# A change to a kernel

A Trainium2 kernel in raw Bass. Each change is traced through the code before it is run; then its result is given, and at the end why.

## The inputs

From the reference program:

~~~python
D_MODEL = 1024
BATCH = 1
SEQ = 256
DEPTH = 2
GRID_W = 64
CTX_LEN = 256
M_HEADS = 4
M_DQK = 128
M_DV = 256
M_CHUNK = 64
M_QK = M_HEADS * M_DQK
M_V = M_HEADS * M_DV
M_GATES = 2 * 2 * M_HEADS
A_HEADS = 8
A_KV_HEADS = 2
A_GROUP = A_HEADS // A_KV_HEADS
A_HD = 128
A_Q = A_HEADS * A_HD
A_KV = A_KV_HEADS * A_HD
Q_BLOCK = 128
ROPE_THETA = 10000.0
C_WIDTH = D_MODEL
CONV_K = 3
D_FF = 4 * D_MODEL
N_MOD = 6
EPS = 1e-6
COL_SIZES = (M_QK, M_QK, M_V, M_V, M_GATES, A_Q, A_KV, A_KV, C_WIDTH, C_WIDTH, C_WIDTH, D_MODEL, D_MODEL, D_MODEL)
IN_COLS = sum(COL_SIZES)
kernel_name = 'hybrid_mlstm_gqa_shortconv_prefix_block'
_drawn_inputs = setup_inputs
def setup_inputs(seed: int = 0) -> dict:
    key = jax.random.key(seed)
    ks = jax.random.split(key, 24)
    nrm = jax.random.normal
    f32 = jnp.float32
    ib = 0.1 * nrm(ks[8], (DEPTH, 2, 1, M_HEADS), f32)
    fb = 3.0 + jnp.linspace(0.0, 3.0, M_HEADS, dtype=f32)[None, None, None, :] + 0.1 * nrm(ks[9], (DEPTH, 2, 1, M_HEADS), f32)
    return {
        'x': nrm(ks[0], (BATCH, SEQ, D_MODEL), f32),
        'c': nrm(ks[1], (BATCH, D_MODEL), f32),
        'ctx': nrm(ks[2], (BATCH, CTX_LEN, D_MODEL), f32),
        'c_ctx': nrm(ks[3], (D_MODEL,), f32),
        'w_ada': nrm(ks[4], (DEPTH, D_MODEL, N_MOD * D_MODEL), f32) * (0.5 * D_MODEL ** -0.5),
        'b_ada': 0.02 * nrm(ks[5], (DEPTH, N_MOD * D_MODEL), f32),
        'norm1': 1.0 + 0.05 * nrm(ks[6], (DEPTH, D_MODEL), f32),
        'norm2': 1.0 + 0.05 * nrm(ks[7], (DEPTH, D_MODEL), f32),
        'w_in': nrm(ks[10], (DEPTH, D_MODEL, IN_COLS), f32) * D_MODEL ** -0.5,
        'mlstm_gate_b': jnp.concatenate([ib, fb], axis=2),
        'mlstm_norm': 1.0 + 0.05 * nrm(ks[11], (DEPTH, M_V), f32),
        'q_norm': 1.0 + 0.05 * nrm(ks[12], (DEPTH, A_HD), f32),
        'k_norm': 1.0 + 0.05 * nrm(ks[13], (DEPTH, A_HD), f32),
        'conv_w': nrm(ks[14], (DEPTH, CONV_K, C_WIDTH), f32) * CONV_K ** -0.5,
        'w_proj_m': nrm(ks[15], (DEPTH, M_V, D_MODEL), f32) * M_V ** -0.5,
        'w_proj_a': nrm(ks[16], (DEPTH, A_Q, D_MODEL), f32) * A_Q ** -0.5,
        'w_proj_c': nrm(ks[17], (DEPTH, C_WIDTH, D_MODEL), f32) * C_WIDTH ** -0.5,
        'w_out': nrm(ks[18], (DEPTH, D_MODEL, D_MODEL), f32) * D_MODEL ** -0.5,
        'w_up': nrm(ks[19], (DEPTH, D_MODEL, D_FF), f32) * D_MODEL ** -0.5,
        'w_down': nrm(ks[20], (DEPTH, D_FF, D_MODEL), f32) * D_FF ** -0.5,
        'final_norm': 1.0 + 0.05 * nrm(ks[21], (D_MODEL,), f32),
    }
def setup_inputs(seed=0):
    import zlib
    import numpy as np
    out = dict(_drawn_inputs(seed))
    spreads = {}
    factors = {'mlstm_norm': 8.0, 'q_norm': 8.0, 'k_norm': 8.0}
    for name, (base, spread) in spreads.items():
        noise = np.random.default_rng([zlib.crc32(name.encode()), seed]).standard_normal(out[name].shape)
        drawn = base * np.exp(spread * noise) if base else spread * noise
        out[name] = __import__('jax').numpy.asarray(drawn.astype(out[name].dtype))
    for name, factor in factors.items():
        out[name] = (out[name] * factor).astype(out[name].dtype)
    return out
~~~

## The kernel

This version passes the check below. Parts that the changes do not touch are left out, as marked.

~~~python
from contextlib import ExitStack
import numpy as np
import concourse.bass as bass
from concourse import mybir
F32 = mybir.dt.float32
F32R = mybir.dt.float32r
ALU = mybir.AluOpType
ACT = mybir.ActivationFunctionType
AX = mybir.AxisListType.X
P = 128
D = 1024
KT = D // P
DEPTH = 2
CTX = 256
LAT = 256
TOK = CTX + LAT
TT = TOK // P
GRID_W = 64
MH, MQK, MV = 4, 128, 256
AH, AKV, AHD = 8, 2, 128
CONV_K = 3
FF = 4 * D
PC = 256
NB = PC // P
NC = D // PC
# ... lines 26 to 28 left out
RAW = 4
AHEAD = 2
HIGH = 3
KH = KT // 2
# ... lines 33 to 42 left out
    ident = np.eye(P, dtype=np.float32)
# ... lines 44 to 64 left out
    row_sum = np.zeros((P, 8), np.float32)
# ... lines 66 to 75 left out
FIRST_COLS = P + 8
C_AT = 2 * (NC - 1)
C_WIDE = C_AT + 32
CONST_COLS = FIRST_COLS + P + LAT + LAT + 32 + 8 + 8
# ... lines 80 to 98 left out
    at, res = 0, []
# ... lines 100 to 112 left out
    for l, m, kind, v in ((0, 2, "sum", 2), (0, 3, "sum", 2), (0, 4, "sum", 2), (0, 5, "pe", 2), (1, 0, "sum", 2),
                          (1, 1, "sum", 2), (1, 2, "sum", 1), (1, 3, "sum", 1), (1, 4, "pe", 2), (1, 5, "pe", 2)):
        groups.append(dict(kind=kind, v=v, pieces=[(l, m, c) for c in range(NC)]))
# ... lines 116 to 128 left out
ADA_GROUPS, ADA, PAIRS = make_ada()
FILL_N2 = [2 * NC, 4 * NC]
FILL_N1 = 3 * NC
def make_plan():
    plan = []
    count = dict(panel=0, ada=0)
    owed = []
    def settle(now=True):
        while owed and (now or owed[0][0] <= count["panel"]):
            owed.pop(0)[1]()
    def panel(kind, l, c, b=0, k="panel"):
        plan.append(dict(k=k, kind=kind, l=l, c=c, b=b))
        if k == "panel":
            count["panel"] += 1
# ... lines 143 to 152 stand in the diff
        for _ in range(n):
            a = count["ada"]
            g = ADA[a]["group"]
            count["ada"] += 1
            step("ada", 0, a=a, g=g)
            if a % NC == NC - 1 and a >= 2 * NC:
                row_turn(count["panel"], g)
# ... lines 160 to 162 left out
        for i, at in enumerate(sums):
# ... lines 164 to 171 left out
        panel(kind, l, c, b, k="part")
        plan[-1]["kts"] = (a, e)
    def head(kind, l, c, b=0):
# ... lines 175 to 178 left out
    def spread_apply(l, n, fill=0):
        step("spread", l, n=n)
        ada(fill)
        for j in range(NC):
            step("apply", l, n=n, j=j)
        heads(l, n)
    for l in range(DEPTH):
        more = l < DEPTH - 1
# ... lines 187 to 302 left out
        for c in range(NC):
            panel("wo", l, c)
            if c:
                step("squares", l, n=2, j=c - 1)
        settle()
# ... lines 308 to 346 stand in the diff
            p += 1
        st["u"] = {}
    for i, st in enumerate(plan):
# ... lines 350 to 352 left out
    def use(st, name, bank):
        st["u"][name] = (bank, uses[bank])
        uses[bank] += 1
    start = dict(k="start", l=0, u={})
    use(start, "par2", 3)
    for st in plan:
        k = st["k"]
        if k == "mean":
            use(st, "ss", 3)
        elif k == "spread":
            use(st, "rs", 3)
# ... lines 364 to 376 stand in the diff
        elif k == "turn_params":
            for i in range(DEPTH):
                use(st, i, 0)
        elif k == "ada":
# ... lines 381 to 430 left out
        elif k in ("scores", "probs"):
            for b in range(3 if st["l"] < DEPTH - 1 else 2):
# ... lines 433 to 443 stand in the diff
def panel_no(kind, l, c, b=0):
    return next(st["p"] for st in PANELS if (st["kind"], st["l"], st["c"], st["b"]) == (kind, l, c, b))
def trunk(nc, x, c, ctx_in, c_ctx, w_ada, b_ada, norm1, norm2, w_in, gate_b, mnorm, qnorm, knorm, conv_w,
          w_pm, w_pa, w_pc, w_out, w_up, w_down, fnorm, consts, out):
    ctx = ExitStack()
    with ctx:
        place = {}
        base = (nc.sbuf_base + 63) // 64 * 64
        def at(name, shape, dt, offset):
            return nc.alloc_sbuf_tensor_at(name, shape, dt, offset=base + offset)
        K16 = KT * TOK * 4
        o = 0
        xT = at("xT", [P, KT, TOK], F32, o); o += K16
        hH = at("hH", [P, KT, TOK], F32R, o); o += K16
        hL = at("hL", [P, KT, TOK], F32R, o); o += K16
        raw = at("raw", [P, RAW, KT, PC], F32, o); o += RAW * KT * PC * 4
        wL = at("wL", [P, RAW, KT, PC], F32R, o - RAW * KT * PC * 4)
        wH = at("wH", [P, HIGH, KT, PC], F32R, o); o += HIGH * KT * PC * 4
        Y = o
        yH = at("yH", [P, KT, TOK], F32R, o); o += K16
        yL = at("yL", [P, KT, TOK], F32R, o); o += K16
# ... lines 465 to 474 left out
        G = o
        merged = at("merged", [P, KT, TOK], F32, o); o += K16
        panel_bytes = KT * PC * 4
        T = G + K16
# ... lines 479 to 506 left out
        c_u = at("c_u", [P, NB, 2, LAT + 2], F32, T + 4096)
        c_acc = at("c_acc", [P, NB, 2, LAT], F32, T + 8256)
        n_sq = at("n_sq", [P, 2, 2, TOK], F32, T)
        n_sum = at("n_sum", [P, TOK], F32, T + 8192)
# ... lines 511 to 517 stand in the diff
        con = at("con", [P, CONST_COLS], F32, o); o += (CONST_COLS * 4 + 31) // 32 * 32
        small = at("small", [P, 32], F32, o); o += 128
# ... lines 520 to 527 stand in the diff
        q_sq = at("q_sq", [P, NB, TOK], F32, A)
        q_sc = at("q_sc", [P, AH, TT], F32, o); o += AH * TT * 4
        one_row = at("one_row", [P, 8], F32R, o); o += 32
# ... lines 531 to 539 left out
        ident, row_sum, rot = con[:, 0:P], con[:, P:FIRST_COLS], con[:, FIRST_COLS:FIRST_COLS + P]
# ... lines 541 to 543 left out
        pp = ctx.enter_context(nc.psum_tensor("pp", [P, 2, NB, TOK], F32))
        pc = ctx.enter_context(nc.psum_tensor("pc", [P, 4, TOK], F32))
        def sem(name):
            return ctx.enter_context(nc.semaphore(name))
        s_small = sem("small_loaded")
# ... lines 549 to 558 left out
        s_raw = [sem(f"raw_loaded{i}") for i in range(RAW)]
        s_out = sem("out_stored")
        wH_ready = sem("weights_high_ready")
        wL_ready = sem("weights_rest_ready")
        panel_done = sem("panel_done")
        slot_free = [sem(f"slot_free{i}") for i in range(2)]
        full = [sem(f"bank_full{i}") for i in range(4)]
        free = [sem(f"bank_free{i}") for i in range(4)]
# ... lines 567 to 569 left out
        c_zeroed = sem("c_wide_zeroed")
        s_par = sem("params_ready")
        x_ready = sem("x_pair_ready")
# ... lines 573 to 582 stand in the diff
        mrs_ready = sem("h_deviation_ready")
        ot_ready = sem("h_turned_scaled")
        wL0_ready = sem("first_weights_rest_ready")
# ... lines 586 to 593 left out
        h_ready = sem("h_ready")
        y_ready = sem("y_ready")
# ... lines 596 to 640 left out
        vones = sem("value_ones")
        orow = sem("ones_row_ready")
        def cols(l):
# ... lines 644 to 651 stand in the diff
                w, at_ = w_in[l], COL[f"g{b}"]
            elif kind == "proj":
                w, at_ = (w_pm, w_pa, w_pc)[b][l], 0
            elif kind == "wo":
                w, at_ = w_out[l], 0
            elif kind == "up":
                w, at_ = w_up[l], b * D
            else:
                w, at_ = w_down[l][b * D:(b + 1) * D, :], 0
            return w.rearrange("(k p) n -> p k n", p=P)[:, :, at_ + c * PC:at_ + (c + 1) * PC]
# ... lines 662 to 675 left out
        y_no, h_no = {}, {}
        n_y = n_h_ = n_x = 0
        x_no = {}
        for st in PLAN:
# ... lines 680 to 686 left out
            elif k == "panel" and st["kind"] == "up":
                y_no[l, "up", st["b"], st["c"]] = n_y; n_y += 1
            elif k == "apply":
                h_no.setdefault((l, st["n"]), n_h_)
# ... lines 691 to 697 stand in the diff
        def x_needed(st):
            l, n, j = st["l"], st["n"], st["j"]
            if n == 2:
                return x_no[l, "wo", 0, j] + 1
            return x_no[l - 1, "down", FF // D - 1, j] + 1
# ... lines 703 to 726 left out
        def bank(eng, u, what=None):
            b, n = u
            eng.wait_ge(full[b], n + 1)
            return pc[:, b, :]
        dchain = sem("vector_chain")
# ... lines 732 to 736 left out
        def _(sp):
            def load_ada(a):
# ... lines 739 to 751 left out
                at_ = (q["m"] * NC + q["c"]) * PC
                sp.dma_start(ada_w[home][:, :, :], w_ada[q["l"]].rearrange("(k p) n -> p k n", p=P)[:, :, at_:at_ + PC]
                             ).then_inc(s_ada[home], 16)
            def load_pair(n):
                q = PAIRS[n]
                if same_pair[n]:
                    sp.wait_ge(acc_ready, same_pair[n][-1] + 1)
                if n == 0:
                    sp.wait_ge(y_ready, y_no[0, "a", NC - 1] + 1)
                elif n == FIRST_PAIRS:
                    sp.wait_ge(h_ready, h_no[0, "m", NC - 1] + 1)
                elif n == FIRST_PAIRS + 1:
                    sp.wait_ge(h_ready, h_no[0, 2] + KT)
                at_ = (q["m"] * NC + 2 * q["j"]) * PC
# ... lines 766 to 776 stand in the diff
                load_ada(a)
            load_panel(0)
            for a in range(NC, 2 * NC):
                load_ada(a)
            load_panel(1)
            sp.dma_start(con[:, FIRST_COLS:CONST_COLS], consts[:, FIRST_COLS:CONST_COLS]).then_inc(s_tables, 16)
            for st in PLAN:
                if st["k"] == "panel" and (st["kind"], st["c"]) == ("mk", 0):
                    l = st["l"]
                    if l:
                        sp.wait_ge(wg_ready, l)
                        sp.wait_ge(gc_ready, l)
                    sp.dma_start(w_gate[:, :, :], w_in[l].rearrange("(k p) n -> p k n", p=P)[
                        :, :, COL["mg"]:COL["mg"] + 16]).then_inc(s_wg, 16)
                    for g in range(2):
# ... lines 792 to 797 stand in the diff
                    load_ada(st["a"])
                if st["k"] != "panel":
                    continue
                p = st["p"]
                if p >= 2:
                    if p >= RAW:
                        sp.wait_ge(panel_done, p - RAW + 1)
                    load_panel(p)
            ov = out[0].rearrange("(t p) d -> p t d", p=P)
            for tt in range(2):
                sp.wait_ge(fa_ready, tt + 1)
                sp.wait_ge(f_ready, tt + 1)
                sp.dma_start(ov[:, tt, :], f_out[:, tt, :]).then_inc(s_out, 16)
            sp.wait_ge(s_out, 32)
        @block.tensor
        def _(pe):
            def claim(u):
                b, n = u
                if n:
                    pe.wait_ge(free[b], n)
                return pc[:, b, :]
# ... lines 819 to 830 stand in the diff
                            pe.wait_ge(wL0_ready, kt // KH + 1)
                        else:
                            pe.wait_ge(wL_ready, 2 * p - 1 + kt // KH)
# ... lines 834 to 849 left out
                for kt in range(KT)[kts]:
                    split_ready(kt)
                    dsts = [pp[:, slot, b, ts_] for b in range(NB)]
                    wh = [wH[:, hs_, kt, b * P:(b + 1) * P] for b in range(NB)]
                    wl = [wL[:, ls_, kt, b * P:(b + 1) * P] for b in range(NB)]
                    first, end = kt == 0, kt == KT - 1
# ... lines 856 to 869 left out
                if end:
                    last.then_inc(panel_done, 1)
            n_norm = 0
            for st in PLAN:
                k, l, u = st["k"], st["l"], st["u"]
                if k == "part":
                    run_panel(st, slice(*st["kts"]))
# ... lines 877 to 884 stand in the diff
                    for kp in range(KT // 2):
                        b = claim(u[kp])
                        for j in range(2):
# ... lines 888 to 892 left out
                elif k == "warm":
                    for i in range(WARM):
                        pe.matmul(pp[:, 1, 1, :], ident, x_in[:, 0, 0:TOK], start=True, stop=True)
                elif k == "turn_params":
                    pe.wait_ge(s_par_rows, 16 * 7 * DEPTH)
# ... lines 898 to 919 stand in the diff
                    for tt in range(norm_cols(st).start // P, TT):
# ... lines 921 to 939 stand in the diff
                    b = claim(u[0]) if i == 0 else pc[:, u[0][0], :]
                    if a == 0:
                        pe.wait_ge(s_silu, 1)
                    pe.wait_ge(s_ada[home], 16 * (len(same_home[a]) + 1))
                    at_ = C_AT - 2 * i
# ... lines 945 to 1136 left out
        def _(act):
# ... lines 1138 to 1155 left out
            for st in PLAN:
# ... lines 1157 to 1238 left out
                elif k == "squares":
# ... lines 1240 to 1243 left out
                    elif j == NC - 1:
                        act.wait_ge(x_ready, x_needed(st) - 1)
                        act.wait_ge(x_half, halves_needed(st))
                    else:
                        act.wait_ge(x_ready, x_needed(st))
                    if j == 0 and n_norm:
                        act.wait_ge(sq_used, 5 * n_norm)
                    elif j == 1 and n_norm:
                        act.wait_ge(nsum_ready, n_norm)
                    elif j >= 2:
                        act.wait_ge(sq_used, 5 * n_norm + 2 * j - 3)
                    if j == NC - 1:
                        act.activation(n_sq[:, 1, 0, ts_], xT[:, KT - 2, ts_], ACT.Square).then_inc(sq_half, 1)
                        if not (l == 0 and st["n"] == 1):
                            act.wait_ge(x_ready, x_needed(st))
# ... lines 1259 to 1297 stand in the diff
                    t0 = 0 if j == 0 else cols(l).start // P
                    if l * 5 + j:
                        act.wait_ge(qrs_ready, l * 5 + j)
                    act.activation(q_sd.rearrange("p (b t) -> p b t", b=NB)[:, :, 0:TT - t0],
                                   b[:, 0:NB * TT].rearrange("p (b t) -> p b t", b=NB)[:, :, 0:TT - t0],
                                   ACT.Sqrt, bias=eps_h if j else eps, scale=float(AHD) if j else 1.0).then_inc(qsd_ready, 1)
                elif k == "apply":
                    ts_ = slice(0, TOK) if not (l == DEPTH - 1 and st["n"] == 2) else cols(l)
                    j = st["j"]
                    if j == 0 and st["n"] == 2:
                        act.wait_ge(panel_done, panel_no("wo", l, NC - 1) + 1)
                    elif j == 0 and l:
                        act.wait_ge(panel_done, panel_no("up", l - 1, NC - 1, 3) + 1)
# ... lines 1311 to 1313 left out
                    for kt in (2 * j, 2 * j + 1):
# ... lines 1315 to 1317 left out
                        for hs, v in norm_halves(st):
                            i = act.activation(hH[:, kt, hs], n_t[:, kt % 2, hs], ACT.Identity,
                                               scale=gain[:, kt, v:v + 1], bias=modT[:, l, sh + kt, v:v + 1])
# ... lines 1321 to 1499 left out
        def _(dve):
            count = [0]
# ... lines 1502 to 1505 left out
            def start_link(ins):
                count[0] += 1
                ins.then_inc(dchain, 1)
            def freed(ins, u):
                ins.then_inc(free[u[0]], 1)
            def split(st):
                p = st["p"]
                for i in range(2):
                    ks = slice(i * KH, (i + 1) * KH)
                    dve.wait_ge(wH_ready, 2 * p + i + 1)
                    dve.tensor_tensor(wL[:, p % RAW, ks, :], raw[:, p % RAW, ks, :], wH[:, p % HIGH, ks, :].bitcast(F32),
                                      ALU.subtract).then_inc(wL_ready, 1)
            n_norm = n_half = n_nt = 0
            for st in PLAN:
# ... lines 1520 to 1526 stand in the diff
                    dve.tensor_copy(c2[:, :, 1], pars[2][:, 8:16]).then_inc(s_par, 1)
                    dve.wait_ge(s_par, 2)
                    dve.wait_ge(s_cexp, 1)
                    link(dve.tensor_scalar(c2e[:, :, :], c2e[:, :, :], 1.0, None, ALU.add))
                    link(dve.reciprocal(c2e[:, :, :], c2e[:, :, :]))
                    dve.tensor_tensor(c2[:, :, :], c2[:, :, :], c2e[:, :, :], ALU.mult).then_inc(s_silu, 1)
                elif k == "turn_x":
                    half = st["half"]
# ... lines 1535 to 1546 left out
                elif k == "turn_params":
                    for i in range(DEPTH):
                        up = u[i]
# ... lines 1550 to 1557 left out
                elif k == "panel":
# ... lines 1559 to 1605 left out
                    elif kind == "cb":
# ... lines 1607 to 1615 left out
                        dve.wait_ge(dchain, count[0])
                        i.then_inc(yf_ready, 1)
                        dve.wait_ge(yf_ready, yf_of[no] + 1)
                        dve.sem_inc(slot_free[slot], 1)
                    elif kind == "up":
                        dve.wait_ge(up_ready, (l * 4 + b_) * NC + c_ + 1)
                        dve.tensor_tensor(y_tmp[:, :, ts_], y_tmp[:, :, ts_], y_tmp[:, :, ts_], ALU.mult).then_inc(yf_ready, 1)
                        no = y_no[l, "up", b_, c_]
                        kts = slice(2 * c_, 2 * c_ + 2)
# ... lines 1625 to 1630 stand in the diff
                        n = x_no[l, kind, b_, c_]
                        for b in range(NB):
                            kt = 2 * c_ + b
# ... lines 1634 to 1643 left out
                        i.then_inc(x_ready, 1)
# ... lines 1645 to 1648 left out
                elif k == "modulation":
# ... lines 1650 to 1653 left out
                    for i in range(0, NC, n):
# ... lines 1655 to 1657 left out
                        bias = pars[l_][:, ROW_ADA + k0:ROW_ADA + k0 + 2 * n].rearrange("p (c i) -> p c i", i=NB
# ... lines 1659 to 1694 left out
                elif k == "squares" and st["j"] < NC - 1:
                    j, ts_ = st["j"], norm_cols(st)
                    dve.wait_ge(sq_ready, NC * n_norm + j + 1)
                    sq, to = n_sq[:, j % 2, :, ts_], n_sum[:, ts_]
                    if j == 0:
                        if n_norm:
                            dve.wait_ge(full[mean_use[n_norm - 1][0]], mean_use[n_norm - 1][1] + 1)
                        dve.tensor_tensor(to, sq[:, 0, :], sq[:, 1, :], ALU.add).then_inc(sq_used, 1)
                    else:
                        dve.wait_ge(sq_used, 5 * n_norm + 2 * j - 1)
                        dve.tensor_tensor(to, to, sq[:, 0, :], ALU.add).then_inc(sq_used, 1)
                        dve.wait_ge(sq_used, 5 * n_norm + 2 * j)
                        dve.tensor_tensor(to, to, sq[:, 1, :], ALU.add).then_inc(sq_used, 1)
                elif k == "squares" and st["j"] == NC - 1:
                    ts_ = norm_cols(st)
                    sq, to = n_sq[:, 1, :, ts_], n_sum[:, ts_]
                    n_norm += 1
                    dve.wait_ge(sq_used, 5 * n_norm)
                    dve.wait_ge(sq_half, n_norm)
# ... lines 1714 to 1724 stand in the diff
                    ts_, hv = norm_cols(st), norm_halves(st)
                    sh, sc = shift_scale(n)
                    r = ROW_N1 if n == 1 else ROW_N2
                    whole = (l, n) != (0, 1)
                    if st["j"] == 0 or st["j"] == 2 and not whole:
# ... lines 1730 to 1734 left out
                        dve.wait_ge(dchain, count[0])
# ... lines 1736 to 1904 left out
                elif k == "scores":
# ... lines 1906 to 1927 left out
                    dve.wait_ge(dchain, count[0])
                    i.then_inc(p_ready, 1)
                elif k == "probs":
                    h = st["h"]
                    nb = 3 if 2 in u else 2
                    for i in range(nb):
                        b = bank(dve, u[i])
                        freed(dve.tensor_copy(prT[:, i * TOK:(i + 1) * TOK], b[:, :]), u[i])
# ... lines 1936 to 1946 stand in the diff
    return sum(per[q] * MH for q in range(l)) + per[l] * (h + 1)
def h_count(l, h, tt):
    n = [TT if q < DEPTH - 1 else TT - CTX // P for q in range(DEPTH)]
# ... lines 1950 to 1955 left out
def kernel(**inputs):
# ... lines 1957 to 1962 left out
    for name in _INS:
        a = _np.ascontiguousarray(inputs[name])
        arrays[f"in_{name}"] = a
        args.append(nc.dram_tensor(f"in_{name}", a.shape, _mybir.dt.from_np(a.dtype), kind="ExternalInput").ap())
    arrays["constants"] = make_constants()
    args.append(nc.dram_tensor("constants", (P, CONST_COLS), F32, kind="ExternalInput").ap())
    args.append(nc.dram_tensor("out", (1, LAT, D), F32, kind="ExternalOutput").ap())
    trunk(nc, *args)
    return _run(nc, [arrays], core_ids=[0]).results[0]["out"]
~~~

## The check

Each version is built for the chip and then run in the instruction-level simulator with its race detector on. The run must end, and the outputs must be finite and agree with the reference within bounds. A version can fail by a data race, a semaphore race, a deadlock, NaN or inf, wrong values, a read of memory that it has not written, or a refusal by the build. The simulator fills memory that was never written with NaN and refuses most reads of bytes that still belong to an earlier tile.

## Change 1, to the kernel above

~~~diff
--- before.py
+++ after.py
@@ -143,10 +143,14 @@
             settle(False)
     def step(k, l, **kw):
         plan.append(dict(k=k, l=l, **kw))
-    def later(at, k, **kw):
-        owed.append((at, lambda: step(k, 0, **kw)))
+    def later(at, k, l=0, **kw):
+        owed.append((at, lambda: step(k, l, **kw)))
         owed.sort(key=lambda q: q[0])
     def row_turn(at, g):
+        if g == len(ADA_GROUPS) - 1:
+            later(at + 1, "adarow", g=g)
+            later(at + 2, "gate_nat", DEPTH - 1, g=g)
+            return
         for wait, k in ((1, "adarow"), (2, "adaturn"), (2, "modulation")):
             later(at + wait, k, g=g)
     def ada(n=1):
@@ -308,39 +312,39 @@
         ada(2)
         step("squares", l, n=2, j=NC - 1)
         step("mean", l, n=2)
-        ada()
-        if l == 0:
+        if more:
+            ada()
+            spread_apply(l, 2, 1)
             at = count["panel"]
             for n, load, sums in ((0, 0, (1, 2, 3)), (1, 4, (5, 6, 7)), (2, 6, (9, 10, 11)), (3, 10, (13, 14, 15)),
                                   (4, 14, (17, 18)), (5, 18, (20, 21)), (6, 21, (23, 24)), (7, 24, (26, 27))):
                 pair(FIRST_PAIRS + n, at + load, [at + i for i in sums])
             for i in range(NC):
                 later(at + 31, "adaload", a=FILL_N1 + i)
-        spread_apply(l, 2, 1)
+        else:
+            step("turn_nat", l, half=0)
+            spread_apply(l, 2, 2)
+            later(count["panel"] + 1, "turn_nat", l, half=1)
         for g in range(FF // D):
             for c in range(NC):
                 panel("up", l, c, g)
             for c in range(NC):
                 panel("down", l, c, g)
-                if g == FF // D - 1 and c:
+                if more and g == FF // D - 1 and c:
                     step("squares", l + 1, n=1, j=c - 1)
-                    if not more:
-                        step("final_turn", DEPTH, n=1, j=c - 1)
+                if not more and g == FF // D - 1 and c % 2:
+                    for tt in range(LAT // P):
+                        step("tail", l, ch=c // 2, tt=tt)
         if more:
             settle()
             ada(2)
-        step("squares", l + 1, n=1, j=NC - 1)
-        if more:
+            step("squares", l + 1, n=1, j=NC - 1)
             step("mean", l + 1, n=1)
             ada()
-        else:
-            step("final_mean", DEPTH, n=1)
-            step("final_turn", DEPTH, n=1, j=NC - 1)
-    step("final", DEPTH)
     assert count["ada"] == len(ADA) and not owed
     p = 0
     uses = [0, 0, 0, 0]
-    group_use = {}
+    group_use, sum_use = {}, {}
     for st in plan:
         if st["k"] == "panel":
             st["p"] = p
@@ -364,13 +368,22 @@
             spread_use = st["u"]
         elif k == "apply":
             st["u"] = spread_use
-        elif k == "final_turn":
-            if st["j"] % 2 == 0:
+        elif k == "turn_nat":
+            for tt in range(LAT // P):
+                use(st, tt, 2 * tt)
+        elif k == "gate_nat":
+            for i in range(2):
+                use(st, i, 3 - 2 * i)
+        elif k == "panel" and st["kind"] == "down" and st["l"] == DEPTH - 1:
+            ch, kh = divmod(st["c"], 2)
+            if (st["b"], kh) == (0, 0):
                 for tt in range(LAT // P):
-                    use(st, tt, 2 * (st["j"] // 2) + tt)
-                turn_use = st["u"]
+                    use(st, tt, 2 * ch + tt)
+                sum_use[ch] = st["u"]
             else:
-                st["u"] = turn_use
+                st["u"] = sum_use[ch]
+        elif k == "tail":
+            st["u"] = {0: sum_use[st["ch"]][st["tt"]]}
         elif k == "turn_x":
             for kt in range(KT // 2):
                 use(st, kt, (0, 3)[kt % 2])
@@ -433,11 +446,6 @@
                 use(st, b, b if k == "scores" or st["l"] < DEPTH - 1 else 2 + b)
         elif k == "attend":
             use(st, 0, 3)
-        elif k == "final":
-            for j in (0, 2):
-                q = next(q for q in plan if q["k"] == "final_turn" and q["j"] == j)
-                for tt in range(LAT // P):
-                    st["u"][j // 2, tt] = q["u"][tt]
     return [start] + plan, p
 PLAN, NPANELS = make_plan()
 PANELS = [st for st in PLAN if st["k"] == "panel"]
@@ -511,7 +519,11 @@
         n_t = at("n_t", [P, 2, TOK], F32, T + 10240)
         n_h = at("n_h", [P, 4, TOK], F32, T + 14336)
         f_out = at("f_out", [P, 2, D], F32, T + 22528)
-        f_x = at("f_x", [P, 2, LAT], F32, T + 30720)
+        x_nat = at("x_nat", [P, 2, D], F32, G)
+        g_nat = at("g_nat", [P, D], F32, G + 8192)
+        fn_nat = at("fn_nat", [P, D], F32, G + 12288)
+        f_t = at("f_t", [P, D // 2], F32, T)
+        f_sq = at("f_sq", [P, D // 2], F32, T + 4096)
         par_rows = [at(f"par_rows{i}", [P, P], F32, T + 30720 + 512 * i) for i in range(3)]
         o = T + 41664
         gs = at("gs", [P, NB, TOK], F32, o); o += NB * TOK * 4
@@ -520,8 +532,9 @@
         mean_d, mean_h, eps = (small[:, i:i + 1] for i in range(3))
         eps_h = small[:, 12:13]
         n_sd, n_rs = small[:, 4:8], small[:, 8:12]
+        f_ss, f_b = small[:, 16:20], small[:, 20:22]
         q_sd, q_rs = small[:, 16:24], small[:, 24:32]
-        pars = [at(f"pars{i}", [P, P if i < 2 else 24], F32, o + 512 * i) for i in range(3)]; o += 1120
+        pars = [at(f"pars{i}", [P, P if i < 2 else 16], F32, o + 512 * i) for i in range(3)]; o += 1120
         A = o
         ada_rows = at("ada_rows", [P, 2, PC], F32, o); o += NB * TOK * 4
         modT = at("modT", [P, 2, 48, 2], F32, o); o += 768
@@ -573,10 +586,16 @@
         sd_ready = sem("deviation_ready")
         nrs_ready = sem("reciprocal_ready")
         nsum_ready = sem("square_sums_ready")
-        fx_ready = sem("final_x_ready")
-        fx_half = sem("final_x_first_tile")
+        s_nat = sem("natural_rows_loaded")
+        xn_ready = sem("natural_x_ready")
+        gn_ready = sem("natural_gate_ready")
+        ft_ready = sem("final_x_ready")
+        fs_ready = sem("final_square_sum_ready")
+        fb_ready = sem("final_first_half_mean_ready")
+        fd_ready = sem("final_deviation_ready")
+        fr_ready = sem("final_reciprocal_ready")
+        fn_ready = sem("final_x_times_norm_ready")
         fa_ready = sem("final_first_half_ready")
-        fx_used = sem("final_x_turned")
         wgz_ready = sem("gate_w_zeroed")
         qsd_ready = sem("q_deviation_ready")
         qrs_ready = sem("q_reciprocal_ready")
@@ -644,8 +663,16 @@
             return slice(0, TOK) if l < DEPTH - 1 else slice(CTX, TOK)
         def halves(l):
             return [(slice(CTX, TOK), 0)] + ([(slice(0, CTX), 1)] if l < DEPTH - 1 else [])
+        def natural(st):
+            return st["kind"] == "down" and st["l"] == DEPTH - 1
+        def wide(t):
+            return t.rearrange("p (k a) n -> p k (a n)", a=2)
         def panel_source(st):
             kind, l, c, b = st["kind"], st["l"], st["c"], st["b"]
+            if natural(st):
+                ch, kh = divmod(c, 2)
+                rows_ = w_down[l][b * D + kh * (D // 2):b * D + (kh + 1) * (D // 2), :]
+                return rows_.rearrange("(k p) n -> p k n", p=P)[:, :, ch * (D // 2):(ch + 1) * (D // 2)]
             if kind in COL:
                 w, at_ = w_in[l], COL[kind]
             elif kind == "gate":
@@ -691,7 +718,7 @@
                 n_h_ += 2
             elif k == "msplit":
                 h_no[l, "m", st["j"]] = n_h_; n_h_ += 1
-            elif k == "panel" and st["kind"] in ("wo", "down"):
+            elif k == "panel" and st["kind"] in ("wo", "down") and not natural(st):
                 x_no[l, st["kind"], st["b"], st["c"]] = n_x; n_x += 1
         taken = [no for key, no in sorted(y_no.items(), key=lambda kv: kv[1]) if key[1] != "a"]
         yf_of = {no: i for i, no in enumerate(taken)}
@@ -766,11 +793,11 @@
                 sp.dma_start(pair_w[q["home"]][:, :, :], w_ada[q["l"]].rearrange("(k p) n -> p k n", p=P)[:, :, at_:at_ + 2 * PC]
                              ).then_inc(s_pair[q["home"]], 16)
             def load_panel(p):
-                sp.dma_start(raw[:, p % RAW, :, :], panel_source(PANELS[p])).then_inc(s_raw[p % RAW], 16)
+                to = raw[:, p % RAW, :, :]
+                sp.dma_start(wide(to) if natural(PANELS[p]) else to, panel_source(PANELS[p])).then_inc(s_raw[p % RAW], 16)
             sp.dma_start(con[:, 0:FIRST_COLS], consts[:, 0:FIRST_COLS]).then_inc(s_small, 16)
             sp.dma_start(par_rows[2][0:8, :], c.rearrange("a (r q) -> (a r) q", q=P)).then_inc(s_small, 16)
             sp.dma_start(par_rows[2][8:16, :], c_ctx.rearrange("(r q) -> r q", q=P)).then_inc(s_small, 16)
-            sp.dma_start(par_rows[2][16:24, :], fnorm.rearrange("(r q) -> r q", q=P)).then_inc(s_small, 16)
             sp.dma_start(x_in[:, 0:2, :], ctx_in[0].rearrange("(t p) d -> p t d", p=P)).then_inc(s_x[0], 16)
             sp.dma_start(x_in[:, 2:4, :], x[0].rearrange("(t p) d -> p t d", p=P)).then_inc(s_x[1], 16)
             for a in range(NC):
@@ -792,6 +819,10 @@
                         for dr in range(2):
                             sp.dma_start(gb[dr * 4:dr * 4 + 4, g:g + 1],
                                          gate_b[l, dr, g].rearrange("(h a) -> h a", a=1)).then_inc(s_wg, 16)
+                if st["k"] == "gate_nat":
+                    sp.wait_ge(h_ready, h_no[DEPTH - 1, "m", NC - 1] + 1)
+                    sp.dma_start(g_nat[:, :], b_ada[DEPTH - 1, 5 * D:6 * D].partition_broadcast(P)).then_inc(s_nat, 16)
+                    sp.dma_start(fn_nat[:, :], fnorm.partition_broadcast(P)).then_inc(s_nat, 16)
                 if st["k"] == "pairload":
                     load_pair(st["n"])
                 elif st["k"] == "adaload":
@@ -819,12 +850,38 @@
             def filled(ins, u):
                 ins.then_inc(full[u[0]], 1)
             high_of = {h_ready: hH_ready, y_ready: yH_ready}
+            def run_sums(st):
+                p, l, b_, u = st["p"], st["l"], st["b"], st["u"]
+                ch, kh = divmod(st["c"], 2)
+                wh, wl = wide(wH[:, p % HIGH, :, :]), wide(wL[:, p % RAW, :, :])
+                first, end = (b_, kh) == (0, 0), (b_, kh) == (FF // D - 1, 1)
+                order = [(k_, tt) for k_ in range(KH) for tt in range(LAT // P)]
+                if end:
+                    order = [(k_, tt) for tt in range(LAT // P) for k_ in range(KH)]
+                banks = [claim(u[tt]) if first else pc[:, u[tt][0], :] for tt in range(LAT // P)]
+                for n, (k_, tt) in enumerate(order):
+                    kt = kh * KH + k_
+                    if n in (0, len(order) // 2) or end and n == KH // 2:
+                        pe.wait_ge(wL_ready, 2 * p - 1 + k_ // (KH // 2))
+                    if n == 0 or not end and tt == 0:
+                        pe.wait_ge(y_ready, y_no[l, "up", b_, (kh * KH + KH - 1 if end else kt) // 2] + 1)
+                    ts_ = slice(CTX + tt * P, CTX + (tt + 1) * P)
+                    pe.matmul(banks[tt], yH[:, kt, ts_], wh[:, k_, :], start=first and k_ == 0, stop=False)
+                    pe.matmul(banks[tt], yH[:, kt, ts_], wl[:, k_, :], start=False, stop=False)
+                    last = pe.matmul(banks[tt], yL[:, kt, ts_], wh[:, k_, :], start=False, stop=end and k_ == KH - 1)
+                    if end and k_ == KH - 1:
+                        filled(last, u[tt])
+                if not end:
+                    last.then_inc(panel_done, 1)
             def run_panel(st, kts=slice(0, KT)):
                 p, kind, l = st["p"], st["kind"], st["l"]
                 slot = p % 2
                 if p >= 2 and kts.start == 0:
                     pe.wait_ge(slot_free[slot], p // 2)
                 hs_, ls_ = p % HIGH, p % RAW
+                if natural(st):
+                    run_sums(st)
+                    return
                 def split_ready(kt):
                     if kt % KH == 0:
                         if p == 0:
@@ -877,8 +934,8 @@
                 elif k == "panel":
                     run_panel(st, slice(st["begun"] if "begun" in st else 0, KT))
                 elif k == "start":
-                    pe.wait_ge(s_small, 64)
-                    filled(pe.transpose(claim(u["par2"])[:, 0:24], par_rows[2][0:24, :], ident[0:24, 0:24]), u["par2"])
+                    pe.wait_ge(s_small, 48)
+                    filled(pe.transpose(claim(u["par2"])[:, 0:16], par_rows[2][0:16, :], ident[0:16, 0:16]), u["par2"])
                 elif k == "turn_x":
                     half = st["half"]
                     pe.wait_ge(s_x[half], 16)
@@ -898,22 +955,15 @@
                     for i in range(DEPTH):
                         b = claim(u[i])
                         filled(pe.transpose(b[:, 0:ROWS], par_rows[i][0:ROWS, :], ident[0:ROWS, 0:ROWS]), u[i])
-                elif k in ("mean", "final_mean"):
-                    if k == "mean":
-                        b = claim(u["ss"])
-                    else:
-                        pe.wait_ge(slot_free[NPANELS % 2], NPANELS // 2)
-                        b = pp[:, NPANELS % 2, 0, :]
+                elif k == "mean":
+                    b = claim(u["ss"])
                     n_norm += 1
                     if n_norm == 1:
                         pe.wait_ge(s_const, 4)
                     pe.wait_ge(nsum_ready, n_norm)
                     for tt in range(norm_cols(st).start // P, TT):
                         last = pe.matmul(b[:, tt:tt + 1], n_sum[:, tt * P:(tt + 1) * P], mean_d, start=True, stop=True)
-                    if k == "mean":
-                        filled(last, u["ss"])
-                    else:
-                        last.then_inc(panel_done, 1)
+                    filled(last, u["ss"])
                 elif k == "spread":
                     b = claim(u["rs"])
                     pe.wait_ge(nrs_ready, n_norm)
@@ -921,19 +971,23 @@
                         last = pe.matmul(b[:, tt * P:(tt + 1) * P], n_rs[:, tt:tt + 1].to_broadcast([P, P]), ident,
                                          start=True, stop=True)
                     filled(last, u["rs"])
-                elif k == "final_turn":
-                    j = st["j"]
-                    pe.wait_ge(fx_half, j + 1)
-                    pe.wait_ge(fx_ready, j + 1)
+                elif k == "turn_nat":
+                    half = st["half"]
+                    pe.wait_ge(x_ready, x_no[l, "wo", 0, 2 * half + 1] + 1)
                     for tt in range(LAT // P):
-                        b = claim(u[tt]) if j % 2 == 0 else pc[:, u[tt][0], :]
-                        for i in range(2):
-                            at_ = (j % 2 * 2 + i) * P
-                            last = pe.transpose(b[:, at_:at_ + P], f_x[:, i, tt * P:(tt + 1) * P], ident)
-                        if j % 2:
-                            filled(last, u[tt])
-                        elif tt:
-                            last.then_inc(fx_used, 1)
+                        b = claim(u[tt])
+                        for i in range(KH):
+                            last = pe.transpose(b[:, i * P:(i + 1) * P],
+                                                xT[:, half * KH + i, CTX + tt * P:CTX + (tt + 1) * P], ident)
+                        filled(last, u[tt])
+                elif k == "gate_nat":
+                    for i in range(2):
+                        b = claim(u[i])
+                        for c in range(2):
+                            r = 2 * (2 * i + c)
+                            last = pe.matmul(b[:, c * PC:(c + 1) * PC], row_sum[:, r:r + 1].to_broadcast([P, P]),
+                                             ada_rows[:, st["g"] % 2, :], start=True, stop=True)
+                        filled(last, u[i])
                 elif k == "ada":
                     a, i = st["a"], ADA[st["a"]]["i"]
                     home = ADA[a]["home"]
@@ -1259,39 +1313,44 @@
                         act.activation(n_sq[:, 1, 1, ts_], xT[:, KT - 1, ts_], ACT.Square).then_inc(sq_ready, 1)
                     else:
                         act.activation(n_sq[:, j % 2, :, ts_], xT[:, 2 * j:2 * j + 2, ts_], ACT.Square).then_inc(sq_ready, 1)
-                elif k in ("mean", "final_mean"):
+                elif k == "mean":
                     t0 = norm_cols(st).start // P
                     n_norm += 1
                     if n_norm == 1:
                         act.wait_ge(s_const, 4)
-                    if k == "mean":
-                        b = bank(act, u["ss"])
+                    b = bank(act, u["ss"])
+                    act.activation(n_sd[:, t0:TT], b[:, t0:TT], ACT.Sqrt, bias=eps).then_inc(sd_ready, 1)
+                elif k == "turn_nat":
+                    half = st["half"]
+                    if half == 0:
+                        act.wait_ge(h_ready, h_no[l, "m", NC - 1] + 1)
+                    for tt in range(LAT // P):
+                        b = bank(act, u[tt])
+                        act.activation(x_nat[:, tt, half * (D // 2):(half + 1) * (D // 2)], b[:, :], ACT.Copy
+                                       ).then_inc(free[u[tt][0]], 1)
+                        last = u[tt]
+                    act.wait_ge(free[last[0]], last[1] + 1)
+                    act.sem_inc(xn_ready, 1)
+                elif k == "tail":
+                    ch, tt = st["ch"], st["tt"]
+                    n = 2 * ch + tt
+                    act.wait_ge(ft_ready, 2 * n + 2)
+                    if n:
+                        act.wait_ge(fs_ready, n)
+                    act.activation(f_sq[:, :], x_nat[:, tt, ch * (D // 2):(ch + 1) * (D // 2)], ACT.Square,
+                                   accum_out=f_ss[:, n:n + 1]).then_inc(fs_ready, 1)
+                    act.wait_ge(fs_ready, n + 1)
+                    if ch == 0:
+                        act.activation(f_b[:, tt:tt + 1], f_ss[:, n:n + 1], ACT.Identity, scale=1.0 / D,
+                                       bias=eps).then_inc(fb_ready, 1)
                     else:
-                        act.wait_ge(panel_done, NPANELS + 1)
-                        b = pp[:, NPANELS % 2, 0, :]
-                    act.activation(n_sd[:, t0:TT], b[:, t0:TT], ACT.Sqrt, bias=eps).then_inc(sd_ready, 1)
-                elif k == "final_turn":
-                    j = st["j"]
-                    act.wait_ge(x_ready, x_needed(st))
-                    if j:
-                        if j % 2:
-                            act.wait_ge(fx_used, j // 2 + 1)
-                        else:
-                            for tt in range(LAT // P):
-                                act.wait_ge(full[u0[tt][0]], u0[tt][1] + 1)
-                    u0 = u
-                    for i in range(2):
-                        g = 16 + 2 * j + i
-                        last = act.activation(f_x[:, i, :], xT[:, 2 * j + i, CTX:TOK], ACT.Copy, scale=pars[2][:, g:g + 1])
-                        if i == 0:
-                            last.then_inc(fx_half, 1)
-                    last.then_inc(fx_ready, 1)
-                elif k == "final":
-                    act.wait_ge(nrs_ready, n_norm)
-                    for tt in range(LAT // P):
-                        b = bank(act, u[0, tt])
-                        act.activation(f_out[:, tt, 0:D // 2], b[:, :], ACT.Copy,
-                                       scale=n_rs[:, CTX // P + tt:CTX // P + tt + 1]).then_inc(fa_ready, 1)
+                        act.wait_ge(fb_ready, tt + 1)
+                        act.activation(n_sd[:, tt:tt + 1], f_ss[:, n:n + 1], ACT.Sqrt, scale=1.0 / D,
+                                       bias=f_b[:, tt:tt + 1]).then_inc(fd_ready, 1)
+                        act.wait_ge(fr_ready, tt + 1)
+                        act.wait_ge(fn_ready, tt + 1)
+                        act.activation(f_out[:, tt, 0:D // 2], f_out[:, tt, 0:D // 2], ACT.Copy,
+                                       scale=n_rs[:, tt:tt + 1]).then_inc(fa_ready, 1)
                 elif k == "qss":
                     j = st["j"]
                     b = bank(act, u[0])
@@ -1520,7 +1579,7 @@
                 k, l, u = st["k"], st["l"], st["u"]
                 if k == "start":
                     up = u["par2"]
-                    freed(dve.tensor_copy(pars[2][:, :], bank(dve, up)[:, 0:24]), up)
+                    freed(dve.tensor_copy(pars[2][:, :], bank(dve, up)[:, 0:16]), up)
                     dve.wait_ge(free[up[0]], up[1] + 1)
                     dve.wait_ge(c_zeroed, 1)
                     dve.tensor_copy(c2[:, :, 0], pars[2][:, 0:8]).then_inc(s_par, 1)
@@ -1625,6 +1684,10 @@
                         dve.wait_ge(yH_ready, no + 1)
                         dve.tensor_tensor(yL[:, kts, ts_], y_tmp[:, :, ts_], yH[:, kts, ts_].bitcast(F32),
                                           ALU.subtract).then_inc(y_ready, 1)
+                    elif natural(st):
+                        if p + 2 < NPANELS:
+                            dve.wait_ge(panel_done, p + 1)
+                            dve.sem_inc(slot_free[slot], 1)
                     elif kind in ("wo", "down"):
                         dve.wait_ge(panel_done, p + 1)
                         g = 16 if kind == "wo" else 40
@@ -1714,11 +1777,10 @@
                     link(dve.tensor_tensor(to, to, sq[:, 0, :], ALU.add))
                     dve.wait_ge(sq_ready, NC * n_norm)
                     dve.tensor_tensor(to, to, sq[:, 1, :], ALU.add).then_inc(nsum_ready, 1)
-                elif k in ("mean", "final_mean"):
+                elif k == "mean":
                     t0 = norm_cols(st).start // P
                     dve.wait_ge(sd_ready, n_norm)
-                    if k == "mean":
-                        dve.sem_inc(free[u["ss"][0]], 1)
+                    dve.sem_inc(free[u["ss"][0]], 1)
                     dve.reciprocal(n_rs[:, t0:TT], n_sd[:, t0:TT]).then_inc(nrs_ready, 1)
                 elif k == "apply":
                     n = st["n"]
@@ -1936,11 +1998,36 @@
                     for i in range(nb):
                         dve.wait_ge(free[u[i][0]], u[i][1] + 1)
                     dve.sem_inc(pT_ready, 1)
-                elif k == "final":
-                    dve.wait_ge(nrs_ready, n_norm)
-                    for tt in range(LAT // P):
-                        b = bank(dve, u[1, tt])
-                        dve.tensor_scalar(f_out[:, tt, D // 2:D], b[:, :], n_rs[:, CTX // P + tt:CTX // P + tt + 1], None,
+                elif k == "gate_nat":
+                    dve.wait_ge(s_nat, 32)
+                    for i in range(2):
+                        b = bank(dve, u[i])
+                        v = g_nat[:, i * (D // 2):(i + 1) * (D // 2)]
+                        freed(dve.tensor_tensor(v, v, b[:, :], ALU.add), u[i])
+                    for i in range(2):
+                        dve.wait_ge(free[u[i][0]], u[i][1] + 1)
+                elif k == "tail":
+                    ch, tt = st["ch"], st["tt"]
+                    n = 2 * ch + tt
+                    cs = slice(ch * (D // 2), (ch + 1) * (D // 2))
+                    b = bank(dve, u[0])
+                    if n == 0:
+                        dve.wait_ge(xn_ready, 2)
+                    dve.tensor_tensor(f_t[:, :], b, g_nat[:, cs], ALU.mult).then_inc(ft_ready, 1)
+                    dve.wait_ge(ft_ready, 2 * n + 1)
+                    v = x_nat[:, tt, cs]
+                    dve.tensor_tensor(v, v, f_t[:, :], ALU.add).then_inc(ft_ready, 1)
+                    dve.wait_ge(ft_ready, 2 * n + 2)
+                    i = dve.tensor_tensor(f_out[:, tt, cs], v, fn_nat[:, cs], ALU.mult)
+                    if ch == 0:
+                        i.then_inc(fn_ready, 1)
+                    else:
+                        start_link(i)
+                        dve.wait_ge(fd_ready, tt + 1)
+                        dve.reciprocal(n_rs[:, tt:tt + 1], n_sd[:, tt:tt + 1]).then_inc(fr_ready, 1)
+                        dve.wait_ge(dchain, count[0])
+                        dve.wait_ge(fr_ready, tt + 1)
+                        dve.tensor_scalar(f_out[:, tt, cs], f_out[:, tt, cs], n_rs[:, tt:tt + 1], None,
                                           ALU.mult).then_inc(f_ready, 1)
 def e_count(l, h):
     per = [sum(len(r) for d in range(2) for r in packed(q, d)) - (2 if q < DEPTH - 1 else 1) for q in range(DEPTH)]
~~~

### Trace

1. Hunks in order.
- `later` gains `l`. `row_turn` gives the last group `adarow` at +1 and `gate_nat` at +2, without `adaturn` or `modulation`.
- Layer 1 gets `turn_nat` halves and `tail` steps; the final_* steps go.
- Bank uses: `turn_nat` 0 and 2, `gate_nat` 3 then 1, layer 1 `down` 2*ch+tt.
- Buffers: `x_nat`, `g_nat`, `fn_nat` in G; `f_t`, `f_sq` at T; `f_ss`, `f_b` in `small`; `pars[2]` is 16 wide. New semaphores s_nat to fn_ready.
- `natural`, `wide`, `panel_source`, `x_no` and `load_panel` change. `fnorm` moves to a broadcast load.
- PE: `run_sums`, the 48 wait, `turn_nat`, `gate_nat`. ACT: `turn_nat`, `tail`. DVE: slot release, `gate_nat`, `tail`.

2. Ada count. Before, layer 1 had `ada(2)`, `ada()` and fill 1: four. Now it has `ada(2)` and fill 2: four. Layer 0 keeps 2+1+1. The assert on `count["ada"]` holds.

3. Plan order in layer 1. Let p0 be the first `up` panel. The last `ada` runs in `spread_apply`, so `row_turn` owes `adarow` at p0+1 and `gate_nat` at p0+2. `turn_nat` half 1 is added later at p0+1, and the sort is stable. The plan reads: panel p0, `adarow`, `turn_nat` 1, panel p0+1, `gate_nat`, panel p0+2. All are settled before `down` g=0 starts at p0+4.

4. Startup. Three small loads make 48. The transpose writes 16 columns and DVE copies 0:16 into a 16-wide tile. Any other wait on s_small would stand in left-out lines and is not guessed at.

5. Weight view. `raw` is [P,8,256] and `wide` gives [P,4,512]. Split half i covers flat 4i..4i+3, which is wide k 2i and 2i+1. `wL_ready` is awaited at 2p-1 for k_=0 and 2p for k_=2. In the non-end order n=4 is k_=2. In the end order n=2 is k_=2. Every read is covered. Rows b*D+kh*512 match kt = kh*4+k_. A 512-column fp32 output fills exactly one bank.

6. Does the missing `panel_done` of an end panel hang? End panels at g=3 are c=1 (p=N-3) and c=3 (p=N-1). DVE at c=1 still waits `panel_done >= N-2`, since N-1 < N. PE's c=1 gives no increment, but c=2 does, reaching N-2. PE's c=2 needs only the slot that c=0 released and its own split. With `AHEAD = 2` that split should precede DVE's c=1 block, though the split call is left out. DVE then frees the slot for c=3, and c=2 and c=3 release nothing. SP's last load needs N-4. No cycle appears in printed lines.

7. Accumulation banks. At g=0, c=0 claims banks 0 and 1, and c=2 claims 2 and 3. start is true only at (0,0) with k_=0, and stop only at the end. Nobody else uses the banks afterwards. `full` is incremented at the end, and each `tail` waits for it. The banks are never claimed again, so the missing release is harmless.

8. `x_nat`. ACT waits only `free` of the last bank before `sem_inc(xn_ready)`. Is the tt=0 copy ordered with DVE's read? The copy increments `free[0]`, PE claims bank 0 for the sums on that count, the sums raise `full[0]`, and DVE's first tail waits on it. That chain closes the tt=0 copies. The tt=1 copies are closed by the explicit wait.

9. `tail`, n=0. DVE writes `f_t` (ft 1), adds (ft 2) and multiplies into `f_out` (fn 1). ACT waits ft 2, squares (fs 1) and writes `f_b[:,0]`. At n=2, ft goes to 5 then 6, ACT squares after fs 2, waits fs 3 and fb 1, and Sqrt computes ss1/D + (ss0/D+eps). DVE waits fd 1 and takes the reciprocal (fr 1), then both scale disjoint halves. At n=3 the counts are ft 8, fs 4, fd 2. `f_t` is rewritten only after DVE's own wait on 2n+2. The store waits fa and f. The arithmetic is x + y*gate, normalised and scaled. These are sound.

10. `g_nat` and `fn_nat`: two loads make 32 and DVE waits for 32. SP waits for the last msplit before overwriting G. DVE adds the PSUM rows to the bias and waits on both frees. The DVE side is sound.

11. PE side of `gate_nat`. It runs `b = claim(u[i])` and then `pe.matmul(..., row_sum..., ada_rows[:, st["g"] % 2, :])`. Who writes `ada_rows`, and what orders it? The writer is the `adarow` step, an evacuation of the ada bank by another engine, since TensorE writes only PSUM. Its code is left out. The branch has no wait of its own, so only the claim could order it.

12. Does the claim do so? i=0 claims bank 3. Could the ada group live in bank 3? The group opens in `ada(2)` before `squares` j=3; then `mean` and `spread` each claim bank 3 before the group's last two pieces. An ada accumulation there would block `mean` for ever, in the passing kernel too, so it is not bank 3. `turn_nat` half 0 likewise claims 0 and 2 inside the group, leaving bank 1 if that step is not to hang. So the claim of bank 3 waits only for the release of `spread`. The claim of bank 1, which would wait for `adarow`, comes at i=1, after two matmuls have read `ada_rows`.

13. Any other order? Between `adarow` and `gate_nat` PE runs `turn_nat` 1 and panel p0+1. The first waits `x_ready` and the frees of half 0, all before `adarow`. Panel p0+1 made its wait for the slot of p0-1 in its head; here it waits for its split, made two panels ahead, and for the `apply` results that it reads, so also before `adarow`. Neither follows `adarow`. The Trainium architecture page states that engines run in parallel and synchronise only through semaphores. On the printed lines the first reads of `ada_rows` are unordered with the write.

14. Weighing. Banks, counts, tail arithmetic and slot release close. The open place is PE reading `ada_rows` in `gate_nat` with bank 3 claimed first. A race detector would report that before wrong gate values were compared. The left-out `adarow` code keeps some doubt. The forecast is a data race on `ada_rows`.

Verdict before the run: it fails with a data race (chance of passing: 42 in 100).

### Result

The version failed with a data race.

~~~text
RaceCondition: Single-core race (core 0)
WRITE(ada_rows_132) without proper synchronization with prior op READ(ada_rows_132) which is PE instruction #8694, but this WRITE is only synchronized with PE instructions through #8660.
Prior Instruction I-12081 :  PE Matmult out=[dt.float32@pc_set+1792:[[2048, 128], [1, 256]]] in=[dt.float32@ada_rows_132_set+256:[[512, 128], [1, 256]], dt.float32@con_127_set+130:[[824, 128], [0, 128]]] start_tensor_calc=True stop_tensor_calc=True tile_size=(128, 128) tile_position=(0, 0)  update:S[bank_full3]++1
Current Instruction I-19025 : DVE TensorCopy wait:S[bank_full1]>=40 out=[dt.float32@ada_rows_132_set+256:[[512, 128], [1, 256]]] in=[dt.float32@pc_set+512:[[2048, 128], [1, 256]]]  update:S[bank_free1]++1
~~~

## Trying a fix

Steps 11 to 13 found this: the PE Matmult into `pc` at 1792, bank 3, reads `ada_rows` before the DVE TensorCopy from bank 1, which raises `bank_free1`. The first claim has to cover that copy, so `gate_nat` should take bank 1 first.

~~~diff
--- before.py
+++ after.py
@@ -374,5 +374,5 @@
         elif k == "gate_nat":
             for i in range(2):
-                use(st, i, 3 - 2 * i)
+                use(st, i, 1 + 2 * i)
         elif k == "panel" and st["kind"] == "down" and st["l"] == DEPTH - 1:
             ch, kh = divmod(st["c"], 2)
~~~

The copy waits for count 40 of `bank_full1`, so it ends use 39 of bank 1. The next claim of that bank should wait for count 40 of `bank_free1`, which the copy raises, and now stands before all four matmuls. PE and DVE both follow `st["u"]`, and each bank keeps one use, so no count shifts. The risk is a later fault in the tail, such as buffer reuse resting on left-out lines; the printed counts look closed. Chance of passing: 85 in 100.

The patched version passed the check.

The run confirms that claiming bank 1 first orders all four `gate_nat` matmuls after the copy; the patched version was not run on a chip. The patch cures the fault and gives up no sound overlap, since each matmul reads `ada_rows`. Claiming both banks before the PE loop would serve too. That no other use of bank 1 lies between the copy and `gate_nat` rests partly on left-out lines, as does the forecast's count.

## Why change 1 failed

The deciding rule, that engines are ordered only by semaphores, comes from the Trainium skill's architecture page. A bank claim orders an SBUF read only when the release it waits for follows the write of that buffer. Before the change no `gate_nat` existed, and the last group's rows went through `adaturn`, whose PE code and waits are left out. That page calls unsynchronised access a real hazard, so a chip could read stale rows and get a wrong gate for columns 0 to 511 (not run).

The trace in hindsight. The forecast of a data race on `ada_rows` was right, and steps 11 to 13 decided it. Step 12 inferred bank 1 for the ada group from which claims would otherwise hang, and step 11 inferred another engine as the writer; the message settles both. Step 13 relied on the left-out place of the split call, and the message shows no ordering there. Step 6 relied on it too, and the patched version, which keeps the slot release code, ends in the simulator without a hang.

To carry over. When a new matmul reads an SBUF buffer and relies on a PSUM bank claim for its order, check that a claim which stands before the first such read waits for a release that follows the write of that buffer.
